# A change to a kernel

A Trainium2 kernel in raw Bass. Each change is traced through the code before it is run; then its result is given, and at the end why.

## The inputs

From the reference program:

~~~python
D_MODEL = 1024
BATCH = 1
SEQ = 1024
DEPTH = 1
DEC_BATCH = 1
DEC_SEQ = 32
PAST_LEN = 1024
CHUNK = 64
N_META = 16
HEAD_DIM = 64
FOX_HEADS = 8
SB_HEADS = 8
FOX_WIDTH = FOX_HEADS * HEAD_DIM
SB_WIDTH = SB_HEADS * HEAD_DIM
Q_BLOCK = 128
NORM_EPS = 1e-6
MASK_VALUE = -1e30
PEER_HEADS = 8
PEER_N_KEYS = 128
PEER_N_EXPERTS = PEER_N_KEYS * PEER_N_KEYS
PEER_DK = 256
PEER_HALF = PEER_DK // 2
PEER_TOPK = 16
PEER_BLOCK = 256
IN_SIZES = (FOX_WIDTH, FOX_WIDTH, FOX_WIDTH, FOX_HEADS, SB_WIDTH, SB_WIDTH, SB_WIDTH, D_MODEL, D_MODEL)
IN_WIDTH = sum(IN_SIZES)
SPLIT_POINTS = tuple(int(s) for s in np.cumsum(IN_SIZES)[:-1])
kernel_name = "gated_fox_stickbreak_peer_stream_step"
_drawn_inputs = setup_inputs
def setup_inputs(seed: int = 0) -> dict:
    key = jax.random.key(seed)
    ks = jax.random.split(key, 24)
    nrm = lambda k, shape, s=1.0: jax.random.normal(k, shape, jnp.float32) * s
    cache_len = N_META + PAST_LEN
    return {
        "x_prompt": nrm(ks[0], (BATCH, SEQ, D_MODEL)),
        "x_sample": nrm(ks[1], (DEC_BATCH, DEC_SEQ, D_MODEL)),
        "cache_fox_k": nrm(ks[2], (DEPTH, DEC_BATCH, cache_len, FOX_HEADS, HEAD_DIM)),
        "cache_fox_v": nrm(ks[3], (DEPTH, DEC_BATCH, cache_len, FOX_HEADS, HEAD_DIM)),
        "cache_fox_logf": jax.nn.log_sigmoid(2.0 + nrm(ks[4], (DEPTH, DEC_BATCH, cache_len, FOX_HEADS), 0.5)),
        "cache_sb_k": nrm(ks[5], (DEPTH, DEC_BATCH, cache_len, SB_HEADS, HEAD_DIM)),
        "cache_sb_v": nrm(ks[6], (DEPTH, DEC_BATCH, cache_len, SB_HEADS, HEAD_DIM)),
        "meta_tokens": nrm(ks[7], (N_META, D_MODEL)),
        "norm_mix": 1.0 + nrm(ks[8], (DEPTH, D_MODEL), 0.02),
        "w_in": nrm(ks[9], (DEPTH, D_MODEL, IN_WIDTH), D_MODEL ** -0.5),
        "b_forget": 2.0 + nrm(ks[10], (DEPTH, FOX_HEADS), 0.1),
        "fox_q_norm": 1.0 + nrm(ks[11], (DEPTH, HEAD_DIM), 0.02),
        "fox_k_norm": 1.0 + nrm(ks[12], (DEPTH, HEAD_DIM), 0.02),
        "w_o_fox": nrm(ks[13], (DEPTH, FOX_WIDTH, D_MODEL), FOX_WIDTH ** -0.5),
        "w_o_sb": nrm(ks[14], (DEPTH, SB_WIDTH, D_MODEL), SB_WIDTH ** -0.5),
        "w_out": nrm(ks[15], (DEPTH, D_MODEL, D_MODEL), D_MODEL ** -0.5),
        "norm_ffn": 1.0 + nrm(ks[16], (DEPTH, D_MODEL), 0.02),
        "w_peer_q": nrm(ks[17], (DEPTH, D_MODEL, PEER_HEADS * PEER_DK), D_MODEL ** -0.5),
        "peer_sub_keys_1": nrm(ks[18], (DEPTH, PEER_N_KEYS, PEER_HALF), PEER_HALF ** -0.5),
        "peer_sub_keys_2": nrm(ks[19], (DEPTH, PEER_N_KEYS, PEER_HALF), PEER_HALF ** -0.5),
        "expert_u": nrm(ks[20], (DEPTH, PEER_N_EXPERTS, D_MODEL), D_MODEL ** -0.5),
        "expert_v": nrm(ks[21], (DEPTH, PEER_N_EXPERTS, D_MODEL), PEER_HEADS ** -0.5),
    }
def setup_inputs(seed=0):
    import zlib
    import numpy as np
    out = dict(_drawn_inputs(seed))
    spreads = {}
    factors = {'cache_fox_logf': 74.27,
     'norm_mix': 2.693,
     'fox_q_norm': 5.33,
     'fox_k_norm': 3.129,
     'norm_ffn': 4.852}
    for name, (base, spread) in spreads.items():
        noise = np.random.default_rng([zlib.crc32(name.encode()), seed]).standard_normal(out[name].shape)
        drawn = base * np.exp(spread * noise) if base else spread * noise
        out[name] = __import__('jax').numpy.asarray(drawn.astype(out[name].dtype))
    for name, factor in factors.items():
        out[name] = (out[name] * factor).astype(out[name].dtype)
    return out
~~~

## The kernel

This version passes the check below. Parts that the changes do not touch are left out, as marked.

~~~python
# ... lines 1 to 4 stand in the diff
F32R = mybir.dt.float32r
BF16 = mybir.dt.bfloat16
U32 = mybir.dt.uint32
ALU = mybir.AluOpType
ACT = mybir.ActivationFunctionType
AX = mybir.AxisListType
P = 128
D = 1024
KD = D // P
HEADS = 8
DH = 64
WID = HEADS * DH
META = 16
NP = META + 1024
NS = 32
PAST = META + 1024
KS = PAST + NS
T = NP + NS
TILES = -(-T // P)
LAST = T - (TILES - 1) * P
SAMPLES = TILES - 1
EPS = 1e-6
MASK = -1e30
KINDS = 2
BANK = 512
START = 1
NK = 128
TOPK = 16
# ... lines 33 to 46 stand in the diff
    return t * P
def query_rows(t):
    return P if t != SAMPLES else NS
def row_parts(t):
    if t != SAMPLES:
        return [(0, 0, P, META + t * P)]
# ... lines 53 to 57 left out
def store_rows(eng, dests, src, t, sem):
    parts = row_parts(t)
    for which, r0, n, at in parts:
        eng.dma_start(dests[which][at:at + n, :], src[r0:r0 + n, :]).then_inc(sem, 16)
    return 16 * len(parts)
class Chain:
    def __init__(self, eng, sem, base=0):
        self.eng, self.sem, self.base, self.n = eng, sem, base, 0
# ... lines 66 to 72 left out
SCRATCH = ("q_fox", "k_fox", None, "q_sb", "k_sb")
NEW = [(0, 1, SAMPLES), (2, 3), (4, 5), (6, 7), ()]
ABREAST = 3
SHARE = {"project": 1.4, "attend": 0.8, "outputs": 0.7, "y": 1.3, "merged": 0.7, "h": 1.3, "norm": 0.7, "turned": 0.7,
         "queries": 0.9, "halves": 0.9, "experts": 0.75}
# ... lines 78 to 83 stand in the diff
        self.s_stored, self.t_stored = {}, {}
        self.all_staged, self.all_turned, self.all_normed, self.all_s, self.all_t = [], [], [], [], []
        staged = normed = turned = 0
        slots, banks = [0] * 2 * ABREAST, [0] * NT
        for g, tiles in enumerate(NEW):
            for c in range(COLS):
                for ti, t in enumerate(tiles):
                    staged += 1
                    self.staged[g, c, ti] = staged
                    slot = self.slot(c, ti)
# ... lines 94 to 111 left out
    def slot(self, c, ti):
        return c % 2 * 2 + ti if ti < 2 else 4 + c % 2
def keys_of(t):
    return META + (t + 1) * P if t != SAMPLES else KS
# ... lines 116 to 122 left out
class Plan:
    def __init__(self):
        self.units, self.pairs, self.cks = [], [], []
        self.first, self.end, self.first_pair = [], [], []
        for g, subs in enumerate(WAVES):
            self.first_pair.append(len(self.pairs))
# ... lines 129 to 145 stand in the diff
            w = keys_of(u[5])
            mine = []
            for c0 in range(0, w, BANK):
                mine.append((len(self.taken), c0, min(c0 + BANK, w)))
                counts[u[-1]] += 1
                self.taken.append((u[-1], counts[u[-1]]))
            self.pieces.append(mine)
        self.turns, at = [], 0
        for u in self.units:
            groups = turn_groups(u[5])
            self.turns.append([(at + i, b) for i, b in enumerate(groups)])
            at += len(groups)
# ... lines 158 to 167 stand in the diff
            steps = [(("project", g, c), "project", SHARE["project"]) for c in range(COLS if NEW[g] else 0)]
            steps += [(("attend", g, s), "attend", SHARE["attend"]) for s in range(self.end[g] - self.first[g])]
            steps += [(("merge", g, s), name[0], SHARE[name[0]]) for s, name in enumerate(merge_steps(self.tiles[g]))]
            first = self.tiles[g - 1][0] * LOTS
            count = self.tiles[g][0] * LOTS - first - (0 if NEW[g] else LEFT)
            total, done = sum(w for _, _, w in steps), 0
# ... lines 174 to 179 left out
        self.rest = range(SAMPLES * LOTS - LEFT, ALL_SLOTS // LOT)
# ... lines 181 to 201 left out
def stream(nc, io, dram, keep, consts):
    plan = Plan()
    proj = Projections()
    cq = keep["cq"]
# ... lines 206 to 209 left out
    with ExitStack() as ctx:
        sb = lambda n, s, d=F32: ctx.enter_context(nc.sbuf_tensor(n, s, d))
        sem = lambda n: ctx.enter_context(nc.semaphore(n))
        uv = [sb(f"uv{i}", [P, 2, D]) for i in range(NU)]
        nr = [sb(f"nr{i}", [P, D]) for i in range(3)]
        held = [sb(f"held{i}", [P, D]) for i in range(2)]
        diag = [sb(f"diag{i}", [P, P]) for i in range(ND)]
        rows_u = sb("rows_u", [P, 4, NK], U32)
        gw = sb("gw", [P, 4, NK])
        dots = [sb(f"dots{i}", [P, LOT]) for i in range(2)]
# ... lines 220 to 230 stand in the diff
        gam = sb("gam", [P, 2, DH])
        bf = sb("bf", [P, HEADS])
        wff = sb("wff", [P, KD, HEADS])
        carry = sb("carry", [HEADS, 1])
        arena = sb("arena", [P, ARENA])
        at = [0]
        def carve(*shape):
            n = 1
            for x in shape:
                n *= x
            at[0] += n
            assert at[0] <= ARENA, at[0]
            flat = arena[:, at[0] - n:at[0]]
            if len(shape) == 1:
# ... lines 245 to 262 stand in the diff
        gate = [carve(KINDS, D) for _ in range(2)]
# ... lines 264 to 278 stand in the diff
        sm = carve(2, HEADS)
        xt = ot
# ... lines 281 to 287 stand in the diff
        assert at[0] <= merged_at - KD * 2 * P
# ... lines 289 to 306 stand in the diff
        pt, pf = pb[:, 4, :], pb[:, 5, :]
        pturn = pb[:, 4:6, :].rearrange("p a (b n) -> p (a b) n", n=P)
# ... lines 309 to 317 left out
        v_stored, c_stored = sem("v_stored"), sem("c_stored")
        ff_ready, ff_mag, ff_log = sem("ff_ready"), sem("ff_mag"), sem("ff_log")
# ... lines 320 to 327 stand in the diff
        probs, inverted = sem("probs"), sem("inverted")
        turned, turned_out = sem("turned_b"), sem("turned_b_out")
        summed_up, o_out = sem("summed_up"), sem("o_out")
        gates_in = [sem(f"gates_in{i}") for i in range(2)]
        x_in = [sem(f"x_in_m{i}") for i in range(2)]
        g_in = sem("g_in")
        chunk_in = [sem(f"chunk_in{i}") for i in range(NW)]
        chunk_used = sem("chunk_used")
        o_turned, ot_out = sem("o_turned"), sem("ot_out")
        y_ready, merged = sem("y_ready"), sem("merged")
# ... lines 338 to 348 left out
        uv_in = [sem(f"uv_in{i}") for i in range(NU)]
# ... lines 350 to 398 left out
                eng.wait_ge(h_ready, 2 * first + (c // 2 - 1) * nt)
        with nc.Block() as block:
# ... lines 401 to 436 stand in the diff
                    sp.dma_start(wring[n % NW], io["w_stream"][c]).then_inc(chunk_in[n % NW], 16)
                def load_half(g, c):
# ... lines 439 to 441 left out
                    src = io["w_main"][c % 2 * 4 * P:(c % 2 + 1) * 4 * P, c // 2 * BANK:(c // 2 + 1) * BANK]
                    sp.dma_start(wring[n % NW].rearrange("p (k n) -> p k n", k=4),
                                 src.rearrange("(k p) n -> p k n", p=P)).then_inc(chunk_in[n % NW], 16)
                def pack_samples():
# ... lines 446 to 448 left out
                    for i in range(4):
                        part, cols = slice(i * NS, (i + 1) * NS), slice(i * NS, (i + 1) * NS)
                        sp.dma_start(rows_pk[part, :], rows_u[0:NS, t % 4, cols]).then_inc(packed, 16)
                        sp.dma_start(gw_pk[part, :], gw[0:NS, t % 4, cols]).then_inc(packed, 16)
                        if i:
                            sp.dma_start(nr[t % 3][part, :], nr[t % 3][0:NS, :]).then_inc(packed, 16)
                def load_rows(g):
                    if g:
                        sp.wait_ge(q_ready, wave_heads(g))
                    for ti, t in enumerate(NEW[g]):
                        r = rows_of(t)
                        sp.dma_start(xt[:, :, ti * P:ti * P + r] if ti < 2 else xt_s,
                                     io["x_t"][:, first_row(t):first_row(t) + r].rearrange("(k p) n -> p k n", p=P)).then_inc(xt_in, 16)
                    if g:
                        sp.wait_ge(h_stored, 16 * plan.tiles[g][0])
                    for ti, t in enumerate(NEW[g]):
                        r = rows_of(t)
                        sp.dma_start(xr[ti][0:r], io["x"][first_row(t):first_row(t) + r, :]).then_inc(xr_in[ti], 16)
                def store_forget(g):
# ... lines 468 to 471 left out
                    if g:
                        t, n = NEW[g][0], 2 * P
                        sp.dma_start(dram["c_p"][:, META + t * P:META + t * P + n], ct[:, 1:1 + n]).then_inc(c_stored, 16)
# ... lines 475 to 477 left out
                def project(g):
                    if not g:
                        sp.dma_start(g_mix[:], io["norm_mix"]).then_inc(small_in, 16)
                        sp.dma_start(gam[:, 0, :], io["fox_q_norm"].partition_broadcast(P)).then_inc(small_in, 16)
                        sp.dma_start(gam[:, 1, :], io["fox_k_norm"].partition_broadcast(P)).then_inc(small_in, 16)
                        sp.dma_start(bf[:], io["b_forget"].partition_broadcast(P)).then_inc(small_in, 16)
                        sp.dma_start(wff[:], io["w_ff"].rearrange("(k p) n -> p k n", p=P)).then_inc(small_in, 16)
                        sp.dma_start(ls[:, 0:PAST], io["cache_logf_t"]).then_inc(small_in, 16)
# ... lines 486 to 488 left out
                    if not g:
                        for i, name in enumerate(("sub_keys_1_t", "sub_keys_2_t")):
                            sp.dma_start(skt[:, i, :], io[name]).then_inc(sk_in, 16)
                    for c in range(COLS):
# ... lines 493 to 497 left out
                        if c == 7 and g:
                            for i in range(NT):
                                sp.wait_ge(t_stored[i], proj.all_t[g][i])
                            for ti in range(len(NEW[g])):
                                sp.wait_ge(s_stored[proj.slot(4, ti)], proj.s_stored[g, 4, ti])
                                sp.wait_ge(s_stored[proj.slot(5, ti)], proj.s_stored[g, 5, ti])
# ... lines 504 to 511 left out
                for g, tiles in enumerate(plan.tiles):
# ... lines 513 to 515 left out
                        sp.wait_ge(q_out, wave_heads(g))
                        sp.wait_ge(named, tiles[0])
                    for i, pair in enumerate(plan.pairs):
# ... lines 519 to 537 stand in the diff
                        sp.wait_ge(h_added, 2 * tiles[0] + len(tiles) + ti + 1)
                        sp.dma_start(dram["h"][first_row(t):first_row(t) + r, :], xh[ti][0:r]).then_inc(h_stored, 16)
                    for c in range(8 + NW, CHUNKS):
# ... lines 541 to 544 left out
            def _(pool):
                def gather(k):
                    if k >= NU:
                        if plan.on_dve(k - NU):
                            pool.wait_ge(summed, dve_slots[k - NU + 1])
                        else:
                            pool.wait_ge(valued, pe_slots[k - NU + 1])
                    pool.indirect_dma_start(out=uv[k % NU][:].rearrange("p a n -> p (a n)"), out_offset=None,
                                            in_=io["expert_uv"][:, :],
                                            in_offset=bass.IndirectOffsetOnAxis(ap=slot_index(k), axis=0)
                                            ).then_inc(uv_in[k % NU], 16)
                def store_tile(t):
                    r = query_rows(t)
                    pool.wait_ge(ended, t + 1)
                    at = t * P
                    dst = io["y_p"][at:at + P, :] if t != SAMPLES else io["y_s"]
                    pool.dma_start(dst, held[t % 2][0:r]).then_inc(y_stored, 16)
                def load_tile(t):
                    r = query_rows(t)
                    pool.wait_ge(h_stored, 16 * (plan.tiles[[t in x for x in plan.tiles].index(True)][-1] + 1))
# ... lines 565 to 569 left out
                    pool.dma_start(held[t % 2][0:r], dram["h"][first_row(t):first_row(t) + r, :]).then_inc(h_in, 16)
# ... lines 571 to 583 left out
            @block.tensor
            def _(pe):
                def scores(n):
# ... lines 587 to 601 stand in the diff
                                                  masks[:, k, m0 - diag_at:c1 - diag_at], start=False, stop=True)
                        mm.then_inc(scored, 1)
                def turn(n, group):
                    g, pair, cki, hp, hh, t, ti, tj, k = plan.units[n]
                    r = query_rows(t)
                    i, blocks = plan.turns[n][group]
                    if group == 0:
                        pe.wait_ge(probs, n + 1)
# ... lines 610 to 616 stand in the diff
                    g, pair, cki, hp, hh, t, ti, tj, k = plan.units[n]
                    r = query_rows(t)
                    pe.wait_ge(turned_out, plan.turns[n][-1][0] + 1)
                    if n:
# ... lines 621 to 628 stand in the diff
                    t = tile_of(b * LOT)
                    for k in range(b * LOT, (b + 1) * LOT):
                        if plan.on_dve(k):
# ... lines 632 to 636 left out
                        pe.wait_ge(uv_in[k % NU], 16 * (k // NU + 1))
                        pe.wait_ge(diag_made, n + 1)
                        for c in range(2):
                            mm = nc.tensor.matmul(pv[:, c * BANK:(c + 1) * BANK], diag[n % ND][:],
                                                  uv[k % NU][:, 1, c * BANK:(c + 1) * BANK], start=n == first, stop=n == last)
                        mm.then_inc(valued, 1)
                def fold():
                    pe.wait_ge(sel_made, 1)
                    pe.wait_ge(closed, 1)
                    for c in range(2):
                        mm = nc.tensor.matmul(pv[0:NS, c * BANK:(c + 1) * BANK], sel[:], held[SAMPLES % 2][:, c * BANK:(c + 1) * BANK],
                                              start=True, stop=True)
                    mm.then_inc(folded, 1)
# ... lines 650 to 653 left out
                def attend(g):
                    n0, units = plan.first[g], plan.end[g] - plan.first[g]
                    for s in range(-2, units + 2):
                        if 2 <= s:
                            values(n0 + s - 2)
                        turns = len(plan.turns[n0 + s - 1]) if 0 < s <= units else 0
# ... lines 660 to 665 left out
                def merge(g):
# ... lines 667 to 670 left out
                    def turn_outputs():
                        pe.wait_ge(o_out, plan.end[g])
                        for ti, t in enumerate(tiles):
# ... lines 674 to 676 left out
                            for k in range(KINDS):
                                for f in range(4):
                                    mm = nc.tensor.transpose(pturn[:, k * 4 + f, 0:r], o[k][ti][0:r, f * P:(f + 1) * P], ident[0:r, 0:r])
# ... lines 680 to 775 left out
                def project(g):
# ... lines 777 to 798 left out
                    def turn_column(c, ti):
# ... lines 800 to 806 left out
                        for f in range(4):
                            mm = nc.tensor.transpose(pt[:, f * P:f * P + r], stage[proj.slot(c, ti)][0:r, f * P:(f + 1) * P], ident[0:r, 0:r])
                        mm.then_inc(col_turned, 1)
                    def turn_logs():
                        pe.wait_ge(logf_ready, g + 1)
                        for ti, t in enumerate(tiles):
                            r = rows_of(t)
                            mm = nc.tensor.transpose(pf[0:HEADS, ti * P:ti * P + r], logf[0:r, ti, :], ident[0:r, 0:r])
                        mm.then_inc(lt_ready, 1)
                    def turn_sums():
                        pe.wait_ge(c_ready, g + 2)
                        at = 1 if g else 1 + META
                        for ti, t in enumerate(tiles):
                            src = ct[:, at + ti * P:at + (ti + 1) * P] if t != SAMPLES else cs[:, PAST:KS]
                            mm = nc.tensor.transpose(pf[0:query_rows(t), ti * HEADS:(ti + 1) * HEADS], src, ident[0:HEADS, 0:HEADS])
                        mm.then_inc(cq_ready, 1)
# ... lines 823 to 841 left out
                for g in range(len(WAVES)):
# ... lines 843 to 845 left out
                        pe.wait_ge(s_used, banks_before(g))
                        pe.wait_ge(q_out, wave_heads(g))
# ... lines 848 to 854 stand in the diff
                    background(b - 1)
                background(plan.rest[-1])
                fold()
            @block.scalar
            def _(act):
                step = Chain(act, act_step)
                def magnitudes(n):
                    g, pair, cki, hp, hh, t, ti, tj, k = plan.units[n]
# ... lines 863 to 873 stand in the diff
                        nc.scalar.activation(mag[0:r, c0:c1], pb[0:r, m % 3, 0:c1 - c0], ACT.Abs).then_inc(piece_taken[1], 1)
                    act.wait_ge(piece_taken[1], plan.taken[plan.pieces[n][-1][0]][1])
                    step(nc.scalar.activation(mag[0:r, 0:w], mag[0:r, 0:w], ACT.Exp, scale=-1.0))
                    nc.scalar.activation(mag[0:r, 0:w], mag[0:r, 0:w], ACT.Ln, bias=1.0).then_inc(magnitude, 1)
# ... lines 878 to 893 stand in the diff
                        act.wait_ge(turned, i + 1)
                        whole = [slot for slot, c0, w in blocks if w == P]
                        copies = [(j, slot, w) for j, (slot, c0, w) in enumerate(blocks) if w < P]
                        src = pb[:, 3 + i % 2, :].rearrange("p (j q) -> p j q", q=P)
# ... lines 898 to 902 left out
                def take_output(n):
                    g, pair, cki, hp, hh, t, ti, tj, k = plan.units[n]
                    r, i, h = query_rows(t), plan.kind_no[n], hp * 2 + hh
                    if k == 0:
# ... lines 907 to 913 stand in the diff
                        if plan.on_dve(k):
                            continue
# ... lines 916 to 918 left out
                        nc.scalar.activation(diag[n % ND][:], ident[:], ACT.Copy,
                                             scale=wgt[b % 2][:, k % LOT:k % LOT + 1]).then_inc(diag_made, 1)
# ... lines 921 to 934 left out
                def attend(g):
                    n0, units = plan.first[g], plan.end[g] - plan.first[g]
# ... lines 937 to 1113 left out
            def _(dve):
# ... lines 1115 to 1120 left out
                def invert(n):
                    g, pair, cki, hp, hh, t, ti, tj, k = plan.units[n]
                    if k:
# ... lines 1124 to 1148 stand in the diff
                        nc.vector.tensor_tensor(z, z, mag, ALU.subtract).then_inc(exponent, 1)
                def dot(b):
                    row = normed_row(tile_of(b * LOT))
                    for k in range(b * LOT, (b + 1) * LOT):
                        dve.wait_ge(uv_in[k % NU], 16 * (k // NU + 1))
                        u = uv[k % NU][:, 0, :]
                        nc.vector.tensor_tensor_reduce(out=u, in0=u, in1=row[:], scale=1.0, scalar=0.0, op0=ALU.mult, op1=ALU.add,
                                                       accum_out=dots[b % 2][:, k % LOT:k % LOT + 1]).then_inc(dotted, 1)
# ... lines 1157 to 1190 left out
                def attend(g):
                    n0, units = plan.first[g], plan.end[g] - plan.first[g]
# ... lines 1193 to 1432 left out
def build(nc, io):
    dram = {
        "q_fox": (WID, T), "k_fox": (WID, T), "q_sb": (WID, T), "k_sb": (WID, T),
        "gates": (T, KINDS * D), "c_p": (HEADS, NP), "c_s": (HEADS, KS), "h": (T, D),
    }
    dram = {n: nc.dram_tensor(f"scratch_{n}", list(s), F32, kind="Internal").ap() for n, s in dram.items()}
    consts, keep = {}, {}
    with ExitStack() as ctx:
        def sb(group, n, s, d=F32):
            group[n] = ctx.enter_context(nc.sbuf_tensor(n, s, d))
# ... lines 1443 to 1446 left out
        sb(keep, "cq", [P, TILES, HEADS])
# ... lines 1448 to 1485 left out
    io = {n: nc.dram_tensor(n, list(v.shape), mybir.dt.from_np(v.dtype), kind="ExternalInput").ap() for n, v in arrays.items()}
    for n, shape, _ in OUTPUTS:
        io[n] = nc.dram_tensor(f"out_{n}", list(shape), F32, kind="ExternalOutput").ap()
# ... lines 1489 to 1491 left out
~~~

## The check

Each version is built for the chip and then run in the instruction-level simulator with its race detector on. The run must end, and the outputs must be finite and agree with the reference within bounds. A version can fail by a data race, a semaphore race, a deadlock, NaN or inf, wrong values, a read of memory that it has not written, or a refusal by the build. The simulator fills memory that was never written with NaN and refuses most reads of bytes that still belong to an earlier tile. The race detector takes semaphore waits and drains, with what follows from them, as order. Queue order serves between TensorE's matmuls and transposes, except in the row-tile case below; on another engine it does not order a compute instruction's write after an earlier compute instruction's read, whatever the distance. It also counts as data races, when nothing orders them, two engines on one PSUM bank and 32-partition quadrant, reads included; two matmuls from different row tiles of one tiling mode into one bank and quadrant; and two Pool instructions in which different Q7 cores both read or both write the same 16 partitions, the cores being counted from each operand's start partition. A wait on an engine's compute instruction covers its earlier compute instructions. Most reads of SBUF or PSUM bytes last written under another tensor's name are refused, padding included.

## Change 1, to the kernel above

~~~diff
--- before.py
+++ after.py
@@ -1,4 +1,5 @@
 from contextlib import ExitStack
+from dataclasses import dataclass
 import concourse.bass as bass
 from concourse import mybir
 F32 = mybir.dt.float32
@@ -33,14 +34,14 @@
 PAIRS = HEADS // 2
 PW = 2 * DH
 LOT = 4
-NU = 10
+NU = 13
 ND = 4
 LOTS = NK // LOT
 WAVES = (((0, 1),), ((2, 3),), ((4, 5),), ((6, 7),), ((8,),))
 CHUNKS = 16
 NW = 3
 CW = 4 * BANK
-ARENA = 22640
+ARENA = 16480
 def rows_of(t):
     return P if t != SAMPLES else LAST
 def first_row(t):
@@ -78,6 +79,15 @@
 LEFT = 16
 ON_VECTOR = {"project": 4, "y": 4, "h": 4, "outputs": 2, "merged": 2, "norm": 2, "turned": 2, "queries": 2, "halves": 0, "experts": 0,
              "samples": 1}
+@dataclass
+class AttentionRoom:
+    kt: list
+    vt: list
+    qt: list
+    ck: list
+    prob: list
+    low: list
+    probt: list
 class Projections:
     def __init__(self):
         self.staged, self.normed, self.turned = {}, {}, {}
@@ -129,17 +139,17 @@
             self.first.append(len(self.units))
             for sub in subs:
                 for hp in range(PAIRS):
-                    for hh in range(2):
-                        for t in sub:
-                            ti = sum(subs, ()).index(t)
-                            for k in range(KINDS):
+                    for k in range(KINDS):
+                        for hh in range(2):
+                            for t in sub:
+                                ti = sum(subs, ()).index(t)
                                 self.units.append((g, len(self.pairs), len(self.cks), hp, hh, t, ti, t - sub[0], k))
-                        self.cks.append((g, sub, hp * 2 + hh))
-                    self.pairs.append((g, sub, hp))
+                            if k == 0:
+                                self.cks.append((g, sub, hp * 2 + hh))
+                        self.pairs.append((g, sub, hp, k))
             self.end.append(len(self.units))
         kinds = [u[-1] for u in self.units]
         self.kind_no = [kinds[:n].count(kinds[n]) for n in range(len(kinds))]
-        self.unit_of = {(k, self.kind_no[n]): n for n, k in enumerate(kinds)}
         self.pieces, self.taken = [], []
         counts = [0, 0]
         for n, u in enumerate(self.units):
@@ -158,10 +168,12 @@
         last = lambda xs, i: max(n for n, u in enumerate(self.units) if u[xs] == i)
         self.pair_last = [last(1, i) for i in range(len(self.pairs))]
         self.ck_last = [max(n for n, u in enumerate(self.units) if u[2] == i and u[-1] == 0) for i in range(len(self.cks))]
-        self.pair_loaded, total = [], [0, 0]
-        for i, (g, sub, hp) in enumerate(self.pairs):
-            total[i % 2] += 16 * (12 if sub[0] == SAMPLES else 8)
-            self.pair_loaded.append(total[i % 2])
+        self.pair_set, self.pair_loaded, total = [], [], [0, 0, 0]
+        for i, (g, sub, hp, k) in enumerate(self.pairs):
+            b = (i - self.first_pair[g]) % (3 if sub[0] == SAMPLES else 2)
+            total[b] += 16 * (6 if sub[0] == SAMPLES else 4)
+            self.pair_set.append(b)
+            self.pair_loaded.append(total[b])
         self.tiles = [sum(subs, ()) for subs in WAVES]
         self.lots, self.kind_of = {}, {}
         for g in range(1, len(WAVES)):
@@ -220,11 +232,13 @@
         gel = [sb(f"gel{i}", [P, LOT]) for i in range(2)]
         wgt = [sb(f"wgt{i}", [P, LOT]) for i in range(2)]
         skt = sb("skt", [P, 2, NK])
-        o = [[sb(f"o{k}{i}", [P, WID]) for i in range(2)] for k in range(KINDS)]
+        o_rows = [sb(f"o{i}", [P, KINDS, WID]) for i in range(2)]
+        o = [[o_rows[i][:, k, :] for i in range(2)] for k in range(KINDS)]
+        xh = [o_rows[i][:].rearrange("p k n -> p (k n)") for i in range(2)]
         rows_pk = sb("rows_pk", [P, NK // 4], U32)
         gw_pk = sb("gw_pk", [P, NK // 4])
         sel = sb("sel", [P, NS])
-        stat = sb("stat", [P, 2, 4])
+        stat = sb("stat", [P, 4, 4])
         st = sb("st", [P, 4])
         ones = sb("ones", [P, 1])
         g_mix = sb("g_mix", [P, KD])
@@ -245,18 +259,18 @@
                 return flat
             names = "abcd"[:len(shape)]
             return flat.rearrange(f"p ({' '.join(names)}) -> p {' '.join(names)}", **{x: y for x, y in zip(names[1:], shape[1:])})
-        at[0] = ARENA - KINDS * (KS + 10 * PW + 2 * P)
-        kt0 = [carve(KS) for _ in range(KINDS)]
-        vt0 = [carve(10, PW) for _ in range(KINDS)]
-        qt0 = [carve(2 * P) for _ in range(KINDS)]
+        at[0] = ARENA - (KS + 10 * PW + 2 * P)
+        kt0, vt0, qt0 = carve(KS), carve(10, PW), carve(2 * P)
         at[0] = 0
-        kt = [[kt0[k], carve(KS)] for k in range(KINDS)]
-        vt = [[vt0[k], carve(10, PW)] for k in range(KINDS)]
-        qt = [[qt0[k], carve(2 * P)] for k in range(KINDS)]
-        ck = [carve(KS) for _ in range(3)]
-        prob = [[carve(KS) for _ in range(2)] for _ in range(KINDS)]
-        low = [carve(KS) for _ in range(2)]
-        probt = [carve(10, P) for _ in range(2)]
+        rooms = [AttentionRoom([kt0, carve(KS)], [vt0, carve(10, PW)], [qt0, carve(2 * P)], [carve(KS) for _ in range(2)],
+                               [carve(KS) for _ in range(4)], [carve(KS) for _ in range(2)], [carve(10, P) for _ in range(2)])]
+        assert at[0] <= ARENA - (KS + 10 * PW + 2 * P)
+        at[0] = 0
+        rooms.append(AttentionRoom([carve(KS) for _ in range(3)], [carve(10, PW) for _ in range(3)], [carve(NS) for _ in range(3)],
+                                   [carve(KS) for _ in range(2)], [carve(KS) for _ in range(4)], [carve(KS) for _ in range(2)],
+                                   [carve(10, NS) for _ in range(2)]))
+        def room(t):
+            return rooms[1 if t == SAMPLES else 0]
         at[0] = 0
         wring = [carve(CW) for _ in range(NW)]
         gates_at = at[0]
@@ -264,15 +278,18 @@
         ot = carve(KD, 2 * P)
         merged_at = at[0]
         mt = carve(KD, 2 * P)
-        xh = [carve(D) for _ in range(2)]
-        project_end = at[0]
-        g_row = carve(D)
-        qh = [carve(2, 2 * P) for _ in range(2)]
-        rest = [carve(4, NK) for _ in range(2)]
         top = [carve(2, HEADS, TOPK) for _ in range(2)]
         idx = [carve(2, HEADS, TOPK).bitcast(U32) for _ in range(2)]
         idf = carve(2, HEADS, TOPK)
         sc, ex, ci = carve(HEADS, TOPK), carve(HEADS, TOPK), carve(HEADS, TOPK).bitcast(U32)
+        g_row = gate[1][:, 1, :]
+        rest = [gate[0][:, 0, i * BANK:(i + 1) * BANK].rearrange("p (j n) -> p j n", j=4) for i in range(2)]
+        qh = [gate[0][:, 1, i * BANK:(i + 1) * BANK].rearrange("p (a q) -> p a q", a=2) for i in range(2)]
+        n2t = ot
+        hit = gate[0].rearrange("p k (h n) -> p (k h) n", h=HEADS // 2).rearrange("p h (a b) -> p h a b", a=TOPK)
+        cand = gate[1].rearrange("p k (h n) -> p (k h) n", h=HEADS // 2)
+        rest2 = mt
+        at[0] = gates_at + KINDS * D
         cab, caf = carve(2, HEADS, TOPK).bitcast(U32), carve(2, HEADS, TOPK)
         picked_e = carve(2, HEADS, TOPK)
         rows_f = carve(NK)
@@ -281,7 +298,7 @@
         at[0] = gates_at
         stage = [carve(BANK) for _ in range(4)]
         sq = carve(BANK)
-        tst_more = [carve(BANK) for _ in range(2)]
+        tst = [carve(BANK) for _ in range(2)]
         ss, rstd = carve(ABREAST), carve(ABREAST)
         hs = carve(ABREAST, 3, HEADS)
         ffz, ffa, logf = carve(ABREAST, HEADS), carve(ABREAST, HEADS), carve(ABREAST, HEADS)
@@ -289,18 +306,12 @@
         at[0] = merged_at
         lt = carve(1 + META + 2 * P)[0:HEADS]
         ct = carve(1 + META + 2 * P)[0:HEADS]
-        at[0] = project_end
-        tst = [carve(BANK) for _ in range(2)]
-        tst += tst_more
-        assert at[0] <= ARENA - KINDS * (KS + 10 * PW + 2 * P)
+        tst += [carve(BANK) for _ in range(2)]
+        assert at[0] <= ARENA - (KS + 10 * PW + 2 * P)
         ls, cs = carve(KS)[0:HEADS], carve(KS)[0:HEADS]
         xt_s = carve(KD, LAST)
-        xr = xh + [carve(D)]
-        stage += [carve(BANK) for _ in range(2)]
-        n2t = ot
-        hit = gate[0].rearrange("p k (h n) -> p (k h) n", h=HEADS // 2).rearrange("p h (a b) -> p h a b", a=TOPK)
-        cand = gate[1].rearrange("p k (h n) -> p (k h) n", h=HEADS // 2)
-        rest2 = mt
+        xr = xh + [uv[0][:, 0, :]]
+        stage += [uv[1 + i][:, 0, 0:BANK] for i in range(2)]
         pv = ctx.enter_context(nc.psum_tensor("pv", [P, D], F32))
         pb = ctx.enter_context(nc.psum_tensor("pb", [P, 6, BANK], F32))
         po = pb[:, 5, 0:DH]
@@ -320,8 +331,8 @@
         logf_ready, lt_ready, lt_out = sem("logf_ready"), sem("lt_ready"), sem("lt_out")
         c_ready, cq_ready, cq_out = sem("c_ready"), sem("cq_ready"), sem("cq_out")
         sk_in = sem("sk_in")
-        pair_in = [sem(f"pair_in{i}") for i in range(2)]
-        ck_in = [sem(f"ck_in{i}") for i in range(3)]
+        pair_in = [sem(f"pair_in{i}") for i in range(3)]
+        ck_in = [sem(f"ck_in{i}") for i in range(2)]
         scored = sem("scored")
         piece_taken = [sem(f"piece_taken{k}") for k in range(KINDS)]
         minimum, magnitude, exponent = sem("minimum"), sem("magnitude"), sem("exponent")
@@ -401,36 +412,37 @@
             @block.sync
             def _(sp):
                 def load_pair(i):
-                    g, sub, hp = plan.pairs[i]
-                    if i >= 2:
-                        sp.wait_ge(summed_up, plan.pair_last[i - 2] + 1)
+                    g, sub, hp, k = plan.pairs[i]
+                    sets = 3 if sub[0] == SAMPLES else 2
+                    if i >= sets:
+                        sp.wait_ge(summed_up, plan.pair_last[i - sets] + 1)
                     rows = slice(hp * PW, (hp + 1) * PW)
-                    t0, n = sub[0], len(sub)
-                    for k, (q, key, v_p, v_s, key_past, v_past) in enumerate((
-                            (dram["q_fox"], dram["k_fox"], io["fv_p"], io["fv_s"], io["cache_fox_k_t"], io["cache_fox_v"]),
-                            (dram["q_sb"], dram["k_sb"], io["sv_p"], io["sv_s"], io["cache_sb_k_t"], io["cache_sb_v"]))):
-                        b = i % 2
-                        here = lambda dst, src: sp.dma_start(dst, src).then_inc(pair_in[b], 16)
-                        if sub[0] != SAMPLES:
-                            w = keys_of(sub[-1])
-                            here(qt[k][b][:, 0:n * P], q[rows, META + t0 * P:META + (t0 + n) * P])
-                            here(kt[k][b][:, 0:w], key[rows, 0:w])
-                            here(vt[k][b][:, 0:t0 + n, :], v_p[META:w, rows].rearrange("(j p) n -> p j n", p=P))
-                            here(vt[k][b][0:META, 8, :], v_p[0:META, rows])
-                        else:
-                            here(qt[k][b][:, 0:NS], q[rows, NP:T])
-                            here(kt[k][b][:, 0:PAST], key_past[rows, :])
-                            here(kt[k][b][:, PAST:KS], key[rows, NP:T])
-                            here(vt[k][b][:, 0:8, :], v_past[META:PAST, rows].rearrange("(j p) n -> p j n", p=P))
-                            here(vt[k][b][0:META, 8, :], v_past[0:META, rows])
-                            here(vt[k][b][0:NS, 9, :], v_s[:, rows])
+                    t0, n, b = sub[0], len(sub), plan.pair_set[i]
+                    kt, vt, qt = room(t0).kt, room(t0).vt, room(t0).qt
+                    q, key, v_p, v_s, key_past, v_past = (
+                        (dram["q_fox"], dram["k_fox"], io["fv_p"], io["fv_s"], io["cache_fox_k_t"], io["cache_fox_v"]),
+                        (dram["q_sb"], dram["k_sb"], io["sv_p"], io["sv_s"], io["cache_sb_k_t"], io["cache_sb_v"]))[k]
+                    here = lambda dst, src: sp.dma_start(dst, src).then_inc(pair_in[b], 16)
+                    if sub[0] != SAMPLES:
+                        w = keys_of(sub[-1])
+                        here(qt[b][:, 0:n * P], q[rows, META + t0 * P:META + (t0 + n) * P])
+                        here(kt[b][:, 0:w], key[rows, 0:w])
+                        here(vt[b][:, 0:t0 + n, :], v_p[META:w, rows].rearrange("(j p) n -> p j n", p=P))
+                        here(vt[b][0:META, 8, :], v_p[0:META, rows])
+                    else:
+                        here(qt[b][:, 0:NS], q[rows, NP:T])
+                        here(kt[b][:, 0:PAST], key_past[rows, :])
+                        here(kt[b][:, PAST:KS], key[rows, NP:T])
+                        here(vt[b][:, 0:8, :], v_past[META:PAST, rows].rearrange("(j p) n -> p j n", p=P))
+                        here(vt[b][0:META, 8, :], v_past[0:META, rows])
+                        here(vt[b][0:NS, 9, :], v_s[:, rows])
                 def load_ck(i):
                     g, sub, h = plan.cks[i]
-                    if i >= 3:
-                        sp.wait_ge(minimum, plan.kind_no[plan.ck_last[i - 3]] + 1)
+                    if i >= 2:
+                        sp.wait_ge(minimum, plan.kind_no[plan.ck_last[i - 2]] + 1)
                     w, r = keys_of(sub[-1]), query_rows(sub[0])
                     src = dram["c_p"] if sub[0] != SAMPLES else dram["c_s"]
-                    sp.dma_start(ck[i % 3][0:r, 0:w], src[h:h + 1, 0:w].to_broadcast([r, w])).then_inc(ck_in[i % 3], 16)
+                    sp.dma_start(room(sub[0]).ck[i % 2][0:r, 0:w], src[h:h + 1, 0:w].to_broadcast([r, w])).then_inc(ck_in[i % 2], 16)
                 def load_chunk(g, c):
                     n = chunk_no(g, 2 * COLS + c)
                     wait_chunk_used(sp, n - NW)
@@ -519,19 +531,23 @@
                         if pair[0] == g:
                             if g == 0 or not NEW[g] or i != plan.first_pair[g]:
                                 load_pair(i)
-                            load_ck(2 * i)
-                            load_ck(2 * i + 1)
+                            if pair[3] == 0:
+                                load_ck(i)
+                                load_ck(i + 1)
                     sp.wait_ge(o_out, plan.end[g])
                     for c in range(NW):
                         load_chunk(g, c)
                     for ti, t in enumerate(tiles):
                         r = query_rows(t)
                         sp.dma_start(gate[ti][0:r], dram["gates"][first_row(t):first_row(t) + r, :].rearrange("p (k n) -> p k n", k=KINDS)).then_inc(gates_in[ti], 16)
+                    sp.wait_ge(o_turned, tiles[-1] + 1)
                     for ti, t in enumerate(tiles):
                         r = query_rows(t)
                         sp.dma_start(xh[ti][0:r], io["x"][first_row(t):first_row(t) + r, :]).then_inc(x_in[ti], 16)
-                    sp.dma_start(g_row, io["norm_ffn"].partition_broadcast(P)).then_inc(g_in, 16)
                     for c in range(NW, 8 + NW):
+                        if c == 7:
+                            sp.wait_ge(merged, 2 * (tiles[-1] + 1))
+                            sp.dma_start(g_row, io["norm_ffn"].partition_broadcast(P)).then_inc(g_in, 16)
                         load_chunk(g, c)
                     for ti, t in enumerate(tiles):
                         r = query_rows(t)
@@ -587,15 +603,15 @@
                     g, pair, cki, hp, hh, t, ti, tj, k = plan.units[n]
                     r, w = query_rows(t), keys_of(t)
                     diag_at = w - r
-                    half = slice(hh * DH, (hh + 1) * DH)
-                    pe.wait_ge(pair_in[pair % 2], plan.pair_loaded[pair])
+                    half, b = slice(hh * DH, (hh + 1) * DH), plan.pair_set[pair]
+                    pe.wait_ge(pair_in[b], plan.pair_loaded[pair])
                     for m, c0, c1 in plan.pieces[n]:
                         if m >= 3:
                             kind, count = plan.taken[m - 3]
                             pe.wait_ge(piece_taken[kind], count)
                         masked = c1 > diag_at
-                        mm = nc.tensor.matmul(pb[0:r, m % 3, 0:c1 - c0], qt[k][pair % 2][half, tj * P:tj * P + r],
-                                              kt[k][pair % 2][half, c0:c1], start=True, stop=not masked)
+                        mm = nc.tensor.matmul(pb[0:r, m % 3, 0:c1 - c0], room(t).qt[b][half, tj * P:tj * P + r],
+                                              room(t).kt[b][half, c0:c1], start=True, stop=not masked)
                         if masked:
                             m0 = max(diag_at, c0)
                             mm = nc.tensor.matmul(pb[0:r, m % 3, m0 - c0:c1 - c0], ident_b[:, 0:r],
@@ -610,7 +626,7 @@
                     if i >= 2:
                         pe.wait_ge(turned_out, i - 1)
                     for j, (slot, c0, w) in enumerate(blocks):
-                        mm = nc.tensor.transpose(pb[0:w, 3 + i % 2, j * P:j * P + r], prob[k][plan.kind_no[n] % 2][0:r, c0:c0 + w],
+                        mm = nc.tensor.transpose(pb[0:w, 3 + i % 2, j * P:j * P + r], room(t).prob[n % 4][0:r, c0:c0 + w],
                                                  ident[0:r, 0:r])
                     mm.then_inc(turned, 1)
                 def values(n):
@@ -621,8 +637,8 @@
                         pe.wait_ge(o_out, n)
                     blocks = key_blocks(t)
                     for j, (slot, c0, w) in enumerate(blocks):
-                        mm = nc.tensor.matmul(po[0:r], probt[n % 2][0:w, slot, 0:r],
-                                              vt[k][pair % 2][0:w, slot, hh * DH:(hh + 1) * DH],
+                        mm = nc.tensor.matmul(po[0:r], room(t).probt[n % 2][0:w, slot, 0:r],
+                                              room(t).vt[plan.pair_set[pair]][0:w, slot, hh * DH:(hh + 1) * DH],
                                               start=j == 0, stop=j == len(blocks) - 1)
                     mm.then_inc(summed_up, 1)
                 def background(b):
@@ -848,7 +864,7 @@
                     if g == 0:
                         pe.wait_ge(sk_in, 32)
                     i = plan.cks.index(next(x for x in plan.cks if x[0] == g))
-                    pe.wait_ge(ck_in[i % 3], 16 * (i // 3 + 1))
+                    pe.wait_ge(ck_in[i % 2], 16 * (i // 2 + 1))
                     attend(g)
                     merge(g)
                 for b in plan.rest:
@@ -863,11 +879,11 @@
                     r, w, i = query_rows(t), keys_of(t), plan.kind_no[n]
                     if k == 0:
                         return
+                    if n >= 4:
+                        act.wait_ge(turned, plan.turns[n - 4][-1][0] + 1)
                     if i >= 2:
-                        before = plan.unit_of[1, i - 2]
-                        act.wait_ge(turned, plan.turns[before][-1][0] + 1)
                         act.wait_ge(exponent, i - 1)
-                    z, mag = prob[1][i % 2], low[i % 2]
+                    z, mag = room(t).prob[n % 4], room(t).low[i % 2]
                     for m, c0, c1 in plan.pieces[n]:
                         act.wait_ge(scored, m + 1)
                         nc.scalar.activation(z[0:r, c0:c1], pb[0:r, m % 3, 0:c1 - c0], ACT.Copy)
@@ -878,16 +894,17 @@
                 def probabilities(n):
                     g, pair, cki, hp, hh, t, ti, tj, k = plan.units[n]
                     r, w, i = query_rows(t), keys_of(t), plan.kind_no[n]
-                    p = prob[k][i % 2][0:r, 0:w]
+                    p = room(t).prob[n % 4][0:r, 0:w]
                     if k == 0:
                         act.wait_ge(minimum, i + 1)
-                        nc.scalar.activation(p, p, ACT.Exp, scale=-1.0, bias=stat[0:r, i % 2, 0:1],
-                                             accum_out=stat[0:r, i % 2, 1:2]).then_inc(probs, 1)
+                        nc.scalar.activation(p, p, ACT.Exp, scale=-1.0, bias=stat[0:r, i % 4, 0:1],
+                                             accum_out=stat[0:r, i % 4, 1:2]).then_inc(probs, 1)
                     else:
                         act.wait_ge(exponent, i + 1)
                         nc.scalar.activation(p, p, ACT.Exp).then_inc(probs, 1)
                 def turn_out(n):
                     r = query_rows(plan.units[n][5])
+                    probt = room(plan.units[n][5]).probt
                     if n >= 2:
                         act.wait_ge(summed_up, n - 1)
                     for i, blocks in plan.turns[n]:
@@ -907,7 +924,7 @@
                         act.wait_ge(inverted, i + 1)
                     act.wait_ge(summed_up, n + 1)
                     nc.scalar.activation(o[k][ti][0:r, h * DH:(h + 1) * DH], po[0:r], ACT.Copy,
-                                         scale=1.0 if k else stat[0:r, i % 2, 2:3]).then_inc(o_out, 1)
+                                         scale=1.0 if k else stat[0:r, i % 4, 2:3]).then_inc(o_out, 1)
                 def diagonals(b):
                     act.wait_ge(weighted, b + 1)
                     for k in range(b * LOT, (b + 1) * LOT):
@@ -1124,25 +1141,25 @@
                         return
                     r, i = query_rows(t), plan.kind_no[n]
                     dve.wait_ge(probs, n + 1)
-                    nc.vector.reciprocal(stat[0:r, i % 2, 2:3], stat[0:r, i % 2, 1:2]).then_inc(inverted, 1)
+                    nc.vector.reciprocal(stat[0:r, i % 4, 2:3], stat[0:r, i % 4, 1:2]).then_inc(inverted, 1)
                 def exponents(n):
                     g, pair, cki, hp, hh, t, ti, tj, k = plan.units[n]
                     r, w, i, h = query_rows(t), keys_of(t), plan.kind_no[n], hp * 2 + hh
-                    p = prob[k][i % 2]
+                    p = room(t).prob[n % 4]
                     if k == 0:
-                        dve.wait_ge(ck_in[cki % 3], 16 * (cki // 3 + 1))
-                        if i >= 2:
-                            dve.wait_ge(turned, plan.turns[plan.unit_of[0, i - 2]][-1][0] + 1)
+                        dve.wait_ge(ck_in[cki % 2], 16 * (cki // 2 + 1))
+                        if n >= 4:
+                            dve.wait_ge(turned, plan.turns[n - 4][-1][0] + 1)
                         for m, c0, c1 in plan.pieces[n]:
                             dve.wait_ge(scored, m + 1)
-                            nc.vector.scalar_tensor_tensor(out=p[0:r, c0:c1], in0=ck[cki % 3][0:r, c0:c1], scalar=cq[0:r, t, h:h + 1],
+                            nc.vector.scalar_tensor_tensor(out=p[0:r, c0:c1], in0=room(t).ck[cki % 2][0:r, c0:c1], scalar=cq[0:r, t, h:h + 1],
                                                            in1=pb[0:r, m % 3, 0:c1 - c0], op0=ALU.subtract,
                                                            op1=ALU.subtract).then_inc(piece_taken[0], 1)
                         dve.wait_ge(piece_taken[0], plan.taken[plan.pieces[n][-1][0]][1])
-                        nc.vector.tensor_reduce(stat[0:r, i % 2, 0:1], p[0:r, 0:w], AX.X, ALU.min).then_inc(minimum, 1)
+                        nc.vector.tensor_reduce(stat[0:r, i % 4, 0:1], p[0:r, 0:w], AX.X, ALU.min).then_inc(minimum, 1)
                     else:
                         dve.wait_ge(magnitude, i + 1)
-                        z, mag = p[0:r, 0:w], low[i % 2][0:r, 0:w]
+                        z, mag = p[0:r, 0:w], room(t).low[i % 2][0:r, 0:w]
                         step(nc.vector.scalar_tensor_tensor(out=mag, in0=z, scalar=0.0, in1=mag, op0=ALU.max, op1=ALU.add))
                         step(nc.vector.tensor_tensor_scan(mag[:, ::-1], ones[0:r, 0:1].to_broadcast([r, w]), mag[:, ::-1], 0.0,
                                                           ALU.mult, ALU.add))
~~~

### Trace

1. Diff in order:
- import of `dataclass`
- `NU` 10→13, `ARENA` 22640→16480
- `AttentionRoom`
- unit order now (hp, k, hh, t), one pair per (hp, k), `unit_of` gone
- `pair_set`, `pair_loaded` over three totals
- `o` and `xh` both views of `o_rows`; `stat` has four rows
- two rooms; `g_row`, `rest`, `qh`, `cab` and neighbours moved onto gate storage; `tst` reordered; third `xr` in `uv[0]`, stages 4 and 5 in `uv[1]`, `uv[2]`
- `pair_in` 2→3, `ck_in` 3→2
- `load_pair`, `load_ck` and their calls
- added `o_turned` and `merged` waits
- PE, ACT and DVE take `room(t)`, `prob[n % 4]`, `stat[.., i % 4, ..]`.

2. Space in bytes per partition. The arena falls by 6160 × 4 = 24640. Three more uv tensors add 3 × 8192 = 24576, and `stat` adds 8 × 4 = 32. `o_rows` equals the old `o`. The net is −32 bytes, so the space that served before still serves.

3. Rooms. Room 0 needs 1072+1280+256+2144+4288+2144+2560 = 13744 against 16480−2608 = 13872. Room 1 needs 3216+3840+96+2144+4288+2144+640 = 16368 ≤ 16480. Project: `merged_at` = 6144+4096+2048 = 12288; lt and ct end at 12834, two `tst` at 13858 ≤ 13872; ls, cs, xt_s end at 16386. Merge: mt ends at 14336, and top, idx, idf, sc, ex, ci end at 16000. All asserts printed hold.

4. Are loads counted properly? A prompt pair issues four DMAs and adds 64; a sample pair issues six and adds 96. Waves 0 to 3 use sets 0,1 with eight pairs each; wave 4 uses pairs 32..39 with sets 0,1,2,0... A set is refilled only after `summed_up` reaches its last user, whose `scores` already waited on the old total. No increment from the next load can meet the old wait.

5. Does the pair ring starve? Prompt pair 2 starts at unit 8 and waits for value 3, issued before PE reaches `scores(8)`. A sample pair j starts at unit 2j and waits for unit 2j−5. PE reaches `scores(2j)` near s = 2j−2, when the values already issued include 2j−5 (its s is 2j−3). Three sets close the question.

6. ck indices. At pair 0, cks 0,1 are loaded; at pair 2, cks 2,3; at pair 38, cks 38,39. `cks.append` at k == 0 gives cki 2hp and 2hp+1, matching. ck 2 waits for the minimum of ck 0's last unit, unit 1, and DVE has then read the row. The targets 16, 32, ... match i//2+1.

7. `prob[n % 4]`. Units 0..3 are kind 0, 4..7 kind 1. Unit 4's ACT copy waits for `turned` of unit 0; unit 8's DVE write waits for unit 4. The occupant's min, Exp and subtract all lie before its transpose. Could the longer run of one kind deadlock? `turned(n-4)` for n = s+2 is unit s−2, turned one step earlier than s. The exact placement of `magnitudes` and `exponents` in the steps is left out, but the distance is no tighter than four units. `low[i % 2]` is freed by `exponent` ≥ i−1, the exact previous reader.

8. Do score banks change hands between engines unsafely? Piece m goes to bank m % 3 and waits for the taker of m−3 using that taker's own kind and count. At the 3→4 boundary DVE's take is awaited before PE writes, and ACT waits `scored`. ACT and DVE do not share the bank at one time.

9. `stat[i % 4]`. The last kind-0 user of a row is i−4, which is n−8 in either wave shape. Its reciprocal waits on `probs`, and its output read by ACT precedes ACT's later `probs` increment, which DVE waits for before rewriting column 2. Columns 0 and 1 are covered through `turned(n-4)` and `minimum`.

10. Does x overwrite `o` before it is transposed? SP first waits `o_out`, then `o_turned` ≥ tiles[-1]+1, then loads `xh`. The increment of `o_turned` is left out; its count per tile matches the name's use only by convention. On re-entry, `load_rows` waits `h_stored` before xr goes into the same storage.

11. Wave 4 has `NEW[4] = ()`. Its first `take_output` writes `o_rows` while wave 3's h stores from `xh` may be outstanding. Is that ordered? SP waits `q_out` and `named`, neither of which is the h DMA. Pool's `load_tile(6)` waits `h_stored` ≥ 16·8. If it comes before tile 6's gathers, the background lots run in the first attention steps carry the order to PE and ACT. That placement, and lines 513 to 515, are left out, so this stays a risk and not a finding.

12. Gate overlays. `g_row` lies at gate[1] second half and loads only after `merged` for all tiles, when gates are read. Could this block? Chunks 0..6 are already issued by then; output products take four chunks, so `merged` needs none from 7 on. `qh` and `rest` are written after h, hence after gates; `hit` follows `top`, which has consumed `rest`. `cab`, `caf`, `picked_e` cover `cand`, consumed when indices exist. The chaining lines between two tiles are left out.

13. uv aliases. xr[2] and stages 4,5 are used only in wave 0, since later NEW has two tiles. The gathers need `named` after wave 0's merge. The final sample stage stores are read by DMA; their closing wait lies in left-out SP lines, where `all_s` exists for all six slots. A gather fills every uv byte before it is dotted, under the same tensor name.

14. The prefetch at kt0 now covers the mt tail, top and idx; the old kt0 at 17424 covered qh, rest, top and idx, so the gate must already follow selection. Mt and `rest2` are finished before selection ends.

15. All printed rings and sums close. The riskiest new access is the x load into `xh` over `o`, closed by `sp.wait_ge(o_turned, tiles[-1] + 1)`; the residual doubt is step 11, a data race if it exists. The forecast is a pass.

Verdict before the run: it passes the check (chance of passing: 69 in 100).

### Result

The version passed the check.

## Why change 1 passed

A near version deadlocked:

~~~text
DeadlockException: Deadlock detected!
simulate(): machine quiescent with 7 timeline(s) still parked — deadlock:
  Core 0: PE waits for SP, SP waits for PE.
  Core 0: PE is stuck at I-11990 (EventSemaphore, just before kernel.py:596): pair_in0 (Sem140) is 1120 and must be >= 1216. SP I-788 (DMACopy, kernel.py:408) would add 16, but SP is stuck at it; 17 more instructions would add to it.
  Core 0: SP is stuck at I-788 (DMACopy, kernel.py:408): summed_up (Sem154) is 129 and must be >= 130. PE I-12020 (Matmult, kernel.py:623) would add 1, but comes 24 instructions after I-11990, where PE is stuck; 14 more instructions would add to it.
[cut]
~~~

From that version to this one (the hunks that bear on the fault; 10 others are left out):

~~~diff
--- before.py
+++ after.py
@@ -159,8 +169,10 @@
         self.pair_last = [last(1, i) for i in range(len(self.pairs))]
         self.ck_last = [max(n for n, u in enumerate(self.units) if u[2] == i and u[-1] == 0) for i in range(len(self.cks))]
-        self.pair_loaded, total = [], [0, 0]
+        self.pair_set, self.pair_loaded, total = [], [], [0, 0, 0]
         for i, (g, sub, hp, k) in enumerate(self.pairs):
-            total[i % 2] += 16 * (6 if sub[0] == SAMPLES else 4)
-            self.pair_loaded.append(total[i % 2])
+            b = (i - self.first_pair[g]) % (3 if sub[0] == SAMPLES else 2)
+            total[b] += 16 * (6 if sub[0] == SAMPLES else 4)
+            self.pair_set.append(b)
+            self.pair_loaded.append(total[b])
         self.tiles = [sum(subs, ()) for subs in WAVES]
         self.lots, self.kind_of = {}, {}
@@ -251,10 +263,13 @@
         kt0, vt0, qt0 = carve(KS), carve(10, PW), carve(2 * P)
         at[0] = 0
-        kt, vt, qt = [kt0, carve(KS)], [vt0, carve(10, PW)], [qt0, carve(2 * P)]
-        ck = [carve(KS) for _ in range(2)]
-        prob = [carve(KS) for _ in range(4)]
-        low = [carve(KS) for _ in range(2)]
-        probt = [carve(10, P) for _ in range(2)]
+        rooms = [AttentionRoom([kt0, carve(KS)], [vt0, carve(10, PW)], [qt0, carve(2 * P)], [carve(KS) for _ in range(2)],
+                               [carve(KS) for _ in range(4)], [carve(KS) for _ in range(2)], [carve(10, P) for _ in range(2)])]
         assert at[0] <= ARENA - (KS + 10 * PW + 2 * P)
+        at[0] = 0
+        rooms.append(AttentionRoom([carve(KS) for _ in range(3)], [carve(10, PW) for _ in range(3)], [carve(NS) for _ in range(3)],
+                                   [carve(KS) for _ in range(2)], [carve(KS) for _ in range(4)], [carve(KS) for _ in range(2)],
+                                   [carve(10, NS) for _ in range(2)]))
+        def room(t):
+            return rooms[1 if t == SAMPLES else 0]
         at[0] = 0
         wring = [carve(CW) for _ in range(NW)]
@@ -317,5 +332,5 @@
         c_ready, cq_ready, cq_out = sem("c_ready"), sem("cq_ready"), sem("cq_out")
         sk_in = sem("sk_in")
-        pair_in = [sem(f"pair_in{i}") for i in range(2)]
+        pair_in = [sem(f"pair_in{i}") for i in range(3)]
         ck_in = [sem(f"ck_in{i}") for i in range(2)]
         scored = sem("scored")
@@ -399,8 +414,10 @@
                 def load_pair(i):
                     g, sub, hp, k = plan.pairs[i]
-                    if i >= 2:
-                        sp.wait_ge(summed_up, plan.pair_last[i - 2] + 1)
+                    sets = 3 if sub[0] == SAMPLES else 2
+                    if i >= sets:
+                        sp.wait_ge(summed_up, plan.pair_last[i - sets] + 1)
                     rows = slice(hp * PW, (hp + 1) * PW)
-                    t0, n, b = sub[0], len(sub), i % 2
+                    t0, n, b = sub[0], len(sub), plan.pair_set[i]
+                    kt, vt, qt = room(t0).kt, room(t0).vt, room(t0).qt
                     q, key, v_p, v_s, key_past, v_past = (
                         (dram["q_fox"], dram["k_fox"], io["fv_p"], io["fv_s"], io["cache_fox_k_t"], io["cache_fox_v"]),
@@ -587,6 +604,6 @@
                     r, w = query_rows(t), keys_of(t)
                     diag_at = w - r
-                    half = slice(hh * DH, (hh + 1) * DH)
-                    pe.wait_ge(pair_in[pair % 2], plan.pair_loaded[pair])
+                    half, b = slice(hh * DH, (hh + 1) * DH), plan.pair_set[pair]
+                    pe.wait_ge(pair_in[b], plan.pair_loaded[pair])
                     for m, c0, c1 in plan.pieces[n]:
                         if m >= 3:
@@ -594,6 +611,6 @@
                             pe.wait_ge(piece_taken[kind], count)
                         masked = c1 > diag_at
-                        mm = nc.tensor.matmul(pb[0:r, m % 3, 0:c1 - c0], qt[pair % 2][half, tj * P:tj * P + r],
-                                              kt[pair % 2][half, c0:c1], start=True, stop=not masked)
+                        mm = nc.tensor.matmul(pb[0:r, m % 3, 0:c1 - c0], room(t).qt[b][half, tj * P:tj * P + r],
+                                              room(t).kt[b][half, c0:c1], start=True, stop=not masked)
                         if masked:
                             m0 = max(diag_at, c0)
@@ -621,6 +638,6 @@
                     blocks = key_blocks(t)
                     for j, (slot, c0, w) in enumerate(blocks):
-                        mm = nc.tensor.matmul(po[0:r], probt[n % 2][0:w, slot, 0:r],
-                                              vt[pair % 2][0:w, slot, hh * DH:(hh + 1) * DH],
+                        mm = nc.tensor.matmul(po[0:r], room(t).probt[n % 2][0:w, slot, 0:r],
+                                              room(t).vt[plan.pair_set[pair]][0:w, slot, hh * DH:(hh + 1) * DH],
                                               start=j == 0, stop=j == len(blocks) - 1)
                     mm.then_inc(summed_up, 1)
~~~

The place most likely to break was the pair ring in the sample wave. The rule comes from the code and the message: a slot's refill must wait only on sums that PE issues before it first needs the new data.

A sample pair now has one kind and one tile, so only two units. By the loop range and the stuck point, PE likely issues scores four units ahead of values.

The near version had two sets. Pair 34 refilled pair 32's set, so SP waited for `plan.pair_last[i - 2] + 1`: unit 129, plus 1, is 130. PE had issued `values(128)`, giving 129, and stood in `scores` for unit 132, waiting for `pair_in0` ≥ 16·64 + 2·96 = 1216, with 1120 present. The missing sum came 24 instructions later on PE.

In this version `sets = 3 if sub[0] == SAMPLES else 2` makes pair 34 wait for pair 31's last unit (127), a count of 128, already met. Pair 35 waits for unit 129, which PE sums one step before it needs pair 35. `pair_set`, `pair_loaded`, the third `pair_in` and the sample room's three buffers keep slots and totals in step. Prompt pairs have four units, so two sets suffice.

On a chip. No chip run of this version is shown, and a pass in the simulator leaves that open.

The trace in hindsight. The forecast was right, and step 5 decided it with the correct counts. Step 4 is false at "A set is refilled only after `summed_up` reaches its last user": pair 32 takes set 0, last used by pair 30, but waits for pair 29; pair 33 takes set 1, last used by 31, and waits for 30. The preceding wave's `sp.wait_ge(o_out, plan.end[g])` covers both. Step 13 is false at "later NEW has two tiles": `NEW[4]` is empty; its conclusion stands. Step 9's "n−8 in either wave shape" misses units 132 and 133, whose `stat` row was last used by units 122 and 123, ten units back; the longer distance leaves its conclusion standing. Steps 7, 10, 11, 12, 13 and 14 rested partly on left-out lines. The pass settles, for the simulator, the h stores of step 11 and the uv aliases of step 13.

To carry over. When a change shrinks the work per buffer load, recount for the smallest case whether the sum that frees a slot is issued before the in-order consumer waits for the slot's next load.
